# A change to a kernel

A Trainium2 kernel in raw Bass. Each change is traced through the code before it is run; then its result is given, and at the end why.

## The inputs

From the reference program:

~~~python
D_MODEL = 2048
BATCH = 1
SEQ = 256
DEPTH = 2
D_MIX = D_MODEL
EPS = 1e-6
SWA_HEAD_DIM = 64
SWA_HEADS = D_MIX // 2 // SWA_HEAD_DIM
SWA_KV_HEADS = 4
SWA_GROUP = SWA_HEADS // SWA_KV_HEADS
SWA_WIDTH = SWA_HEADS * SWA_HEAD_DIM
SWA_KV_WIDTH = SWA_KV_HEADS * SWA_HEAD_DIM
WINDOW = 128
ROT_DIM = SWA_HEAD_DIM // 4
ROPE_THETA = 500000.0
SG_WIDTH = D_MIX // 4
SG_GROUPS = 8
SG_GROUP_DIM = SG_WIDTH // SG_GROUPS
SG_CHUNK = 128
GLA_HEADS = 4
GLA_WIDTH = D_MIX // 4
GLA_DV = GLA_WIDTH // GLA_HEADS
GLA_DK = GLA_DV // 2
GLA_KEY_WIDTH = GLA_HEADS * GLA_DK
GLA_GATE_RANK = 16
GLA_GATE_TAU = 16.0
GLA_CHUNK = 64
IN_SIZES = (SWA_WIDTH, SWA_KV_WIDTH, SWA_KV_WIDTH,
            SG_WIDTH, SG_WIDTH,
            GLA_KEY_WIDTH, GLA_KEY_WIDTH, GLA_WIDTH,
            GLA_GATE_RANK,
            D_MIX)
IN_PROJ_WIDTH = SWA_WIDTH + 2 * SWA_KV_WIDTH + 2 * SG_WIDTH + 2 * GLA_KEY_WIDTH + GLA_WIDTH + GLA_GATE_RANK + D_MIX
CHUNK = 64
Q_BLOCK = 128
HA = 8
HB = 4
def setup_inputs(seed=0):
    out = dict(first_inputs(seed))
    for name, value in second_inputs(seed + 1).items():
        if name != "x":
            out[name + "_2"] = value
    return out
def setup_inputs(seed=0):
    import zlib
    import numpy as np
    out = dict(_drawn_inputs(seed))
    spreads = {}
    factors = {'swa_sinks': 7.861,
     'sg_ln_g': 6.328,
     'sg_ln_b': 8.0,
     'gla_b_gate': 3.141,
     'gla_norm_g': 2.973,
     'attn_norm_2': 3.655,
     'q_a_norm_2': 8.0,
     'kv_a_norm_2': 8.0,
     'lambda_q1_2': 7.929,
     'lambda_q2_2': 3.064,
     'lambda_k2_2': 3.648,
     'diff_subln_2': 5.616,
     'rel_bias_2': 7.268,
     'final_norm_2': 2.797}
    for name, (base, spread) in spreads.items():
        noise = np.random.default_rng([zlib.crc32(name.encode()), seed]).standard_normal(out[name].shape)
        drawn = base * np.exp(spread * noise) if base else spread * noise
        out[name] = __import__('jax').numpy.asarray(drawn.astype(out[name].dtype))
    for name, factor in factors.items():
        out[name] = (out[name] * factor).astype(out[name].dtype)
    return out
~~~

## The kernel

This version passes the check below. Parts that the changes do not touch are left out, as marked.

~~~python
from contextlib import ExitStack
import itertools
import math
import numpy as np
import concourse.bass as bass
from concourse import mybir
F32 = mybir.dt.float32
F32R = mybir.dt.float32r
I32 = mybir.dt.int32
ACT = mybir.ActivationFunctionType
ALU = mybir.AluOpType
AX = mybir.AxisListType
P = 128
TOK = 2
# ... lines 15 to 28 left out
COLS = 512
LINE = 512
HD = 64
QH, KVH = 16, 4
# ... lines 33 to 35 left out
GH, GDK, GDV, RANK = 4, 64, 128, 16
LEVELS = 7
# ... lines 38 to 49 left out
for _name, _n in (("ident", 128), ("inv_freq", HALF), ("ones", 128), ("swa", 256), ("chunk", 256), ("tril", 128),
# ... lines 51 to 53 left out
CONST_W = _at
CONST_FIRST = CONST_COLS["ones"][0]
def constants():
    q = np.arange(P)[:, None]
    k = np.arange(2 * P)[None, :]
    c = np.zeros((P, CONST_W), np.float32)
    def put(name, v):
        a, n = CONST_COLS[name]
        c[:, a:a + n] = v
    put("ident", np.eye(P))
    put("ones", 1.0)
    dist = q + P - k
    put("swa", np.where((dist >= 0) & (dist < P), 0.0, -BIG))
    put("chunk", np.where(k // 64 <= (q + P) // 64, 0.0, -BIG))
    put("tril", (q <= np.arange(P)[None, :]))
    f1 = np.float32(500000.0) ** (-(np.arange(HALF, dtype=np.float32) * np.float32(2.0 / 16)))
    put("inv_freq", f1[None, :])
    f2 = np.float32(10000.0) ** (-np.arange(32, dtype=np.float32) / np.float32(32))
    ang = np.arange(2 * P, dtype=np.float32)[:, None] * f2[None, :]
    lay = lambda v: v.reshape(2, P, 32).transpose(1, 0, 2).reshape(P, 64)
    put("cos2", lay(np.cos(ang.astype(np.float64))))
# ... lines 75 to 81 stand in the diff
        lv.append((s // b == late // b) & (s % b < b // 2))
    levels = np.concatenate([m.astype(np.int32) for m in lv], axis=1)
    slopes = (2.0 ** (-8.0 * (np.arange(4, dtype=np.float32) + 1.0) / 4)).astype(np.float32)
    d2 = np.abs(q + P - k).astype(np.float32)
    ok = k // 64 <= (q + P) // 64
    diff = np.concatenate([np.where(ok, -sl * d2, -BIG).astype(np.float32) for sl in slopes], axis=1)
    return c, levels, diff
def band():
    q, k = np.arange(P)[:, None], np.arange(2 * P)[None, :]
    return np.clip(q - k + 191, 0, REL - 1)
class Tally:
    def __init__(self):
        self.n = {}
    def __call__(self, sem, by=1):
        self.n[sem.name] = self.n.get(sem.name, 0) + by
        return self.n[sem.name]
    def so_far(self, sem):
        return self.n.get(sem.name, 0)
QUARTERS = 4
QC = KC // QUARTERS
def weight_products():
# ... lines 103 to 112 left out
    for l in range(DEPTH):
# ... lines 114 to 120 left out
        for name, k0, cnt in (("oa", 0, 8), ("ob", 8, 4), ("oc", 12, 4)):
# ... lines 122 to 146 left out
        self.groups = [(k, min(per, chunks - k)) for k in range(0, chunks, per)]
    def steps(self):
        tiles, groups = range(self.tiles), range(len(self.groups))
# ... lines 150 to 170 left out
def build(nc, io):
    ctx = ExitStack()
    with ctx:
# ... lines 174 to 192 left out
        K = {n: cst[:, a:a + w] for n, (a, w) in CONST_COLS.items()}
        ident = K["ident"]
# ... lines 195 to 208 left out
        x = sb("x", [P, TOK, D])
        hT_at = cursor[0]
        hT_both = sb("hT_both", [P, KC, 2, 2 * P], F32R)
        hT_hi, hT_lo = hT_both[:, :, 0], hT_both[:, :, 1]
        raw = sb("raw", [P, RAW_SLOTS, GROUP])
        ring_end = cursor[0]
        w_lo = at("w_lo", [P, RAW_SLOTS, GROUP], F32R, ring_end - 4 * RAW_SLOTS * GROUP)
        def blocks(slot, cnt, width):
            return slot[:, 0:cnt * width].rearrange("p (c n) -> p c n", n=width)
        w_hi = sb("w_hi", [P, SPLIT_SLOTS, GROUP], F32R)
        def hi_blocks(slot, cnt, width):
            pitch = (width + 3) // 4 * 4
            return blocks(w_hi[:, slot], cnt, pitch)[:, :, 0:width]
        hf = sb("hf", [P, 2, 2, 2 * P])
        work_at = cursor[0]
        A1 = Area(work_at)
        proj = A1("proj", [P, TOK, W1])
        sinks = A1("sinks", [P, DEPTH, QH])
        gnorm = A1("gnorm", [P, DEPTH, GDV])
        gup = A1("gup", [RANK, DEPTH, GH * GDK])
# ... lines 229 to 235 stand in the diff
        keys2 = [v[:].rearrange("p k n -> p (k n)") for v in (glx, glb)]
        rotation_tmp = [v[:, i, 0:(QH + KVH) * HALF] for v in (glx, glb) for i in range(2)]
        A1g = Area(A1.end)
        probs = A1("probs", [P, 2, COLS + 8])
        probsT = A1("probsT", [P, 2, COLS])
        gle = A1g("gle", [P, 2, 2, 2 * P])
        glf = A1g("glf", [P, 2, 2, 2 * P])
        A1k = Area(A1.end)
        q1T = A1("q1T", [P, QH // 2, 2 * P])
        k1T = A1("k1T", [P, KVH, 2 * P])
        probs_last = A1("probs_last", [P, COLS + 8])
        sgln = hf[:].rearrange("p a c n -> p a (c n)")
        ones_row = q1T[0:1, 0, 0:P]
        gq = A1k("gq", [P, 2, 2, 2 * P])
        gk = A1k("gk", [P, 2, 2 * P])
        qlev = [proj[:, i, C_SV:C_CQ].rearrange("p (v k n) -> p v k n", v=2, k=2) for i in range(2)]
        klev = [proj[:, i, C_K:C_SU].rearrange("p (k n) -> p k n", k=2) for i in range(2)]
        pairs = A1k("pairs", [P, 3, COLS])
        cgT = pairs[0:RANK, 2, 0:2 * P]
        probs_more = proj[:, 1, C_Z + 2 * COLS:C_Z + 3 * COLS + 8]
        raw_more = A1("raw_more", [P, MORE_SLOTS, GROUP])
        w_lo_more = at("w_lo_more", [P, MORE_SLOTS, GROUP], F32R, A1.end - 4 * MORE_SLOTS * GROUP)
# ... lines 258 to 262 left out
        oc = gle[:, :, :, :].rearrange("p a b n -> p (a b n)")
# ... lines 264 to 318 left out
        for area, end in ((A1, nc.sbuf_usable_end), (A2, nc.sbuf_usable_end), (A2m, nc.sbuf_usable_end),
                          (A1k, A1.end), (A2v, kv_at + 4 * 2 * HA * VA)):
            assert area.end <= end, (area.start, area.end, end)
        ps = ctx.enter_context(nc.psum_tensor("ps", [P, 8, COLS], F32))
# ... lines 323 to 325 left out
        class S:
# ... lines 327 to 342 left out
            act_bank_filled = sem("act_bank_filled")
            act_bank_drained = sem("act_bank_drained")
            dve_bank_filled = sem("dve_bank_filled")
# ... lines 346 to 352 left out
            var_ready = sem("var_ready")
            rstd_ready = sem("rstd_ready")
            rotated = sem("rotated")
            neg_max_ready = sem("neg_max_ready")
# ... lines 357 to 363 left out
            gla_padded = sem("gla_padded")
# ... lines 365 to 419 left out
        def plan(*parts, mods=()):
# ... lines 421 to 431 left out
            for step, (_, _, times) in enumerate(steps):
                L = state["L"] + step
                for _ in range(times):
                    if mods:
                        mods_at.setdefault(L, []).append(mod_group(*mods.pop(0)))
                while loaded <= min(step + AHEAD, len(steps) - 1):
                    job, q, _ = steps[loaded]
# ... lines 439 to 455 left out
        def product(name, lhs, **how):
            _, _, _, chunks, col0, ncols, width = shapes[name]
# ... lines 458 to 467 left out
        for l in range(DEPTH):
            parts += [(job, ()) for job in (
# ... lines 470 to 472 left out
                *[product(f"{name}{l}", hT, lhs0=k0, evac="dve") for name, k0 in (("oa", 0), ("ob", 8), ("oc", 12))],
# ... lines 474 to 479 left out
        slots, uses, before = [], [], []
# ... lines 481 to 484 left out
        for G in range(len(loads)):
            count = [count for first, count in changes if first <= G or first == changes[0][0]][-1]
            s = slots[-1] + 1 if G and slots[-1] + 1 < count else 0
            before.append(last_use.get(s))
            uses.append(uses[last_use[s]] + 1 if s in last_use else 1)
            slots.append(s)
            last_use[s] = G
        def raw_at(G):
            s = slots[G]
            return raw[:, s] if s < RAW_SLOTS else raw_more[:, s - RAW_SLOTS]
        def raw_pair_at(G):
            s = slots[G]
            v = raw[:, s:s + 2] if s < RAW_SLOTS else raw_more[:, s - RAW_SLOTS:s - RAW_SLOTS + 2]
            return v.rearrange("p s n -> p (s n)")
        def lo_at(G):
            s = slots[G]
            return w_lo[:, s] if s < RAW_SLOTS else w_lo_more[:, s - RAW_SLOTS]
        def landed(eng, G):
            eng.wait_ge(raw_landed[slots[G]], 16 * uses[G])
        def each_group(jobs_):
# ... lines 505 to 510 stand in the diff
                at.setdefault(L, []).append((jobs[name], first + b))
        def after(name, *steps):
            return [jobs[name].L + k for k in steps]
        for name in ("ina0", "in1", "c20"):
            lead(name, *after(name, 0), at=lead_first)
        lead("ina0", *after("ina0", 0), first=1)
        lead("in1", *after("in1", 0, 5, 8, 11, 14, 17, 20), first=1)
        lead("c20", *after("c20", 0, 1, 2, 3, 4, 5, 6), first=1)
        for q, name in enumerate(("inb0", "inc0", "ind0")):
            lead(name, *after(name, -2, -1), first=2 * q + 2)
        for l in range(DEPTH):
            lead(f"out{l}", *after(f"out{l}", -5, -4, -3, -2, -1, 0, 3, 4))
            lead(f"uqn{l}", *after(f"uqn{l}", -3, -2))
            lead(f"oa{l}", *after(f"oa{l}", -4, -3, -2, -1))
            lead(f"ob{l}", *after(f"ob{l}", -4, -3), first=4)
            lead(f"oc{l}", *after(f"oc{l}", -4, -3), first=6)
            lead(f"up{l}0", *after(f"up{l}0", -4, -3, -2, -1, 0, 1, 2, 3))
        lead("c21", *after("c21", -4, -3, -2, -1, 1, 2, 3, 4))
        led = {job.name for at in (lead_first, lead_at) for steps in at.values() for job, _ in steps}
        y_at = {L: (l, k) for l in range(DEPTH) for k, L in enumerate(after(f"out{l}", -9, -5, 1))}
# ... lines 531 to 555 left out
        def take(steps, k):
            for _ in range(k):
                next(steps)
        def finish(steps):
            for _ in steps:
# ... lines 561 to 586 left out
        class Mixer:
# ... lines 588 to 596 left out
            def e(self, g):
                t, hs = self.groups[g]
                width = (t + 1) * P + (1 if self is swa else 0)
# ... lines 600 to 606 left out
        def repeat(ap, times):
            return ap.unsqueeze(1).broadcast_to([ap.shape[0], times, ap.shape[-1]])
# ... lines 609 to 622 left out
        swa = Mixer(QH, HD, HD ** -0.5, (probs[:, 0], probs[:, 1], probs_more, probs_last), probsT, halved=True)
        swa.half_q = lambda h: q1T[:, h // 2]
        swa.half_k = lambda h: k1T[:, h // (QH // KVH)]
        swa.v = lambda h, kk: proj[:, kk, C_V + (h // 4) * HD:C_V + (h // 4 + 1) * HD]
        swa.prep = head_pairs(proj, C_Q, P, P, QH // 2, q1T)
        swa.prep += [([(0, P, flat(k1T[:, h:h + 2]))], [keys2[t][:, (h + a) * P:(h + a + 1) * P] for a in range(2) for t in range(TOK)])
                     for h in range(0, KVH, 2)]
        swa.masks = lambda t, hs: [(0, len(hs), repeat(K["swa"][:, (1 - t) * P:], len(hs)))]
        swa.out = lambda t, hs: proj[:, t, C_Q:C_Q + QH * HD].rearrange("p (h d) -> p h d", d=HD)[:, hs[0]:hs[-1] + 1:2]
# ... lines 632 to 641 left out
        mla.masks = lambda t, hs: [(0, len(hs), repeat(K["chunk"][:, (1 - t) * P:], len(hs)))]
# ... lines 643 to 660 left out
        def halves_of(v, lev):
            b = v.rearrange("p k (b n) -> p (k b) n", n=2 ** lev)
            return b[:, :, 0:2 ** lev // 2], b[:, :, 2 ** lev // 2:]
        def early(v, lev, all_of_it=False):
            if lev > LEVELS:
                return v[:, :, 0:P]
            return v if all_of_it else halves_of(v, lev)[0]
        GLA_SLOTS = 3 + LEVELS + 1 + 3
# ... lines 669 to 692 left out
        def x_complete(eng, l, half):
            if half == 1:
                eng.wait_ge(S.dve_evacuated, jobs[f"oc{l}"].E + 4)
            elif l:
# ... lines 697 to 700 left out
        def _(sp):
# ... lines 702 to 717 left out
        def _(pool):
# ... lines 719 to 724 left out
            pool.memset(minus_half[:], -0.5).then_inc(S.pool_step, 1)
            pool.wait_ge(S.pool_step, 1)
            pool.dma_start(stat[:, 32:34].bitcast(I32), io["positions"]).then_inc(S.positions_landed, 16)
            rsqrt(2)
            pool.wait_ge(S.group_multiplied, jobs["ind0"].L)
            for dst, src in ((cst[:, CONST_FIRST:], io["const"][:, CONST_FIRST:]), (cols2[:], io["cols2"]),
                             (sinks[:], io["swa_sinks"].partition_broadcast(P)),
                             (gnorm[:], io["gla_norm_g"].partition_broadcast(P)),
                             (gup[:], io["gla_w_gate_up"].rearrange("l r n -> r l n")),
                             (levels[:], io["levels"])):
                pool.dma_start(dst, src).then_inc(S.small_landed, 16)
            for l in range(DEPTH):
                if l:
                    rsqrt(1, 1)
                    pool.wait_ge(S.rstd_ready, n.so_far(S.var_ready))
                    pool.wait_ge(S.x_ready, 4 * l)
                pool.wait_ge(S.lhs_ready, KC // 2 * (2 * l + 1))
                pool.dma_start(sgln[:, 0], io["sg_ln_g"][l].partition_broadcast(P)).then_inc(S.norm_rows_landed, 16)
                pool.dma_start(sgln[:, 1], io["sg_ln_b"][l].partition_broadcast(P)).then_inc(S.norm_rows_landed, 16)
                if l == 0:
# ... lines 745 to 750 stand in the diff
                rsqrt(1, 0)
                if l == 0:
                    rsqrt(1, 1)
                    rsqrt(1, 0)
                else:
                    rsqrt(1, 1)
            for l in range(DEPTH):
                x_complete(pool, l, 0)
                pool.dma_start(lam4[:], io["lambdas"][l].partition_broadcast(P)).then_inc(S.rows_landed, 16)
                pool.dma_start(bias_d[:], io["diff_bias"].rearrange("p (h k) -> p h k", h=4)).then_inc(S.rows_landed, 16)
                rsqrt(2)
                rsqrt(4, 4)
                pool.wait_ge(S.mla_done, l + 1)
                pool.dma_start(bias_c[:], io["rel"][l]).then_inc(S.rows_landed, 16)
                pool.dma_start(subln[:], io["diff_subln_2"][l].partition_broadcast(P)).then_inc(S.rows_landed, 16)
                rsqrt(8)
                rsqrt(2)
            pool.wait_ge(S.group_multiplied, jobs["down11"].L + 2 * len(jobs["down11"].groups))
            pool.dma_start(frow[:], io["final_norm_2"].partition_broadcast(P)).then_inc(S.rows_landed, 16)
            rsqrt(1, 0)
            rsqrt(1, 1)
        @block.scalar
        def _(act):
            n = Tally()
            def link(ins):
                ins.then_inc(S.act_step, 1)
                act.wait_ge(S.act_step, n(S.act_step))
# ... lines 778 to 794 left out
            def evacuate(job, i):
# ... lines 796 to 820 left out
                for t in range(TOK):
# ... lines 822 to 826 left out
                    elif kind == "uqr":
                        dst = qr[:, t]
                    elif kind == "uv":
# ... lines 830 to 837 left out
            def split_bank(dst, b, scale=None, bias=None, layer=None):
                act.wait_ge(S.act_bank_filled, n(S.act_bank_filled))
# ... lines 840 to 844 left out
                src = ps[:, 6 + (n.so_far(S.act_bank_filled) - 1) % 2]
                if scale is None:
                    act.activation(hf[:, u % 2].rearrange("p c n -> p (c n)"), src, ACT.Copy).then_inc(S.act_bank_drained, 1)
                    act.wait_ge(S.act_bank_drained, n.so_far(S.act_bank_filled))
                else:
                    for c in range(2):
# ... lines 851 to 854 left out
                        a.then_inc(S.act_bank_drained if c else S.act_step, 1)
                    act.wait_ge(S.act_step, n(S.act_step))
                    act.wait_ge(S.act_bank_drained, n.so_far(S.act_bank_filled))
# ... lines 858 to 899 left out
            def x_squares(t):
                for half in range(2):
                    act.wait_ge(S.x_ready, 2 * t + half + 1)
                    act.activation(q1T[:, 0:4].rearrange("p h n -> p (h n)"), x[:, t, half * GROUP:(half + 1) * GROUP],
                                   ACT.Square, accum_out=stat[:, 16 + 4 * t + half:17 + 4 * t + half]
# ... lines 905 to 912 left out
            def split(job, b):
# ... lines 914 to 916 left out
                elif job.kind == "c2":
# ... lines 918 to 920 left out
                elif job.kind == "uqn":
                    split_bank(cT_hi, b, cols2[:, l, 32:36])
                elif job.kind == "up":
# ... lines 924 to 928 left out
            def wide():
                prev = None
                for job, i, j, L, splits in ahead(order):
# ... lines 932 to 938 left out
                    elif job.tail > 1 and i == job.tiles - 1 and j >= len(job.groups) - TOK:
# ... lines 940 to 973 left out
            def bank_copy(dst, width=COLS, scale=1.0):
                parts_copy([(0, dst.shape[0], dst)], width, scale)
            def parts_copy(parts, width=COLS, scale=1.0):
                act.wait_ge(S.act_bank_filled, n(S.act_bank_filled))
                b = 6 + (n.so_far(S.act_bank_filled) - 1) % 2
# ... lines 979 to 983 left out
                a.then_inc(S.act_bank_drained, 1)
            def attention(m, l):
# ... lines 986 to 989 left out
                if m.halved:
                    for s in range(0, len(m.groups) + 2, 2):
                        for g in m.joined(s - 2):
                            bank_copy(m.turned(g))
# ... lines 994 to 998 left out
                for s in range(len(m.groups) + m.lags[l]):
                    g = s - m.lags[l] + 1
                    if 0 <= g < len(m.groups):
                        bank_copy(m.probsT[:, g % 2])
# ... lines 1003 to 1005 left out
            def exponentials(m, g):
                hs, r = m.groups[g][1], g % 4
                act.wait_ge(S.neg_max_ready, n(S.neg_max_ready))
                for j in range(len(hs)):
                    e = m.e(g)[:, j]
                    a = act.activation(e, e, ACT.Exp, bias=smax[:, r, j:j + 1], accum_out=ssum[:, r, j:j + 1])
                    if j < len(hs) - 1:
                        link(a)
                a.then_inc(S.probs_ready, 1)
            f = lambda ap: ap.rearrange("p k n -> p (k n)")
            def gla(l):
                bank_copy(cgT, 2 * P)
                parts_copy([(0, GDK, gq[0:GDK, 0]), (GDK, P, gq[GDK:P, 1])], scale=GDK ** -0.5)
                yield
                bank_copy(gk[:].rearrange("p k n -> p (k n)"))
                act.wait_ge(S.gla_logits, l + 1)
                link(act.activation(f(gle[:, 0]), f(gle[:, 0]), ACT.Exp, scale=-1.0))
                act.activation(f(gle[:, 0]), f(gle[:, 0]), ACT.Ln, bias=K["ones"][:, 0:1]).then_inc(S.gla_ln, 1)
                yield
                yield
                for lev in range(1, LEVELS + 2):
                    act.wait_ge(S.gla_dist, n(S.gla_dist))
                    if lev >= 3:
# ... lines 1029 to 1036 stand in the diff
                    yield
                local = attention(swa, l)
                next(local)
                yield
                next(local)
                if l == 0:
                    d = jobs["ind0"]
                    act.wait_ge(S.dve_evacuated, d.E + 6)
                    u = proj[:, :, C_SU:C_CQ]
                    act.activation(u, u, ACT.Gelu_apprx_tanh).then_inc(S.gelu_ready, 1)
                yield
                next(local)
                if l == 0:
                    act.wait_ge(S.group_multiplied, d.L + d.tiles * len(d.groups))
                    for t in range(TOK):
                        a = act.activation(proj[:, t, d.turns * d.width:C_Z], ps[:, bank(d, d.turns, t), 0:d.width], ACT.Copy)
                    a.then_inc(S.pinned_copied, 1)
                yield
                yield from local
                for _ in range(spatial_slots(l)):
                    yield
# ... lines 1058 to 1101 left out
            for l in range(DEPTH):
                c2, oc_, up = (jobs[name] for name in (f"c2{l}", f"oc{l}", f"up{l}0"))
# ... lines 1104 to 1113 left out
                act.wait_ge(S.act_step, n.so_far(S.act_step))
# ... lines 1115 to 1132 left out
        def _(dve):
            n = Tally()
            def link(ins):
                ins.then_inc(S.dve_step, 1)
                dve.wait_ge(S.dve_step, n(S.dve_step))
# ... lines 1138 to 1169 left out
            def take_parts(job, p, k):
# ... lines 1171 to 1178 left out
                if k == 1:
# ... lines 1180 to 1183 left out
                    dve.wait_ge(S.dve_step, n.so_far(S.dve_step))
# ... lines 1185 to 1201 left out
            def tail(job, t):
# ... lines 1203 to 1207 left out
                if job.kind == "out":
# ... lines 1209 to 1223 left out
                    else:
                        for half in range(2):
                            update(t, slice(half * GROUP, (half + 1) * GROUP))
# ... lines 1227 to 1239 left out
            def closing(job):
# ... lines 1241 to 1256 left out
                for half in range(2):
                    update(1, slice(half * GROUP, (half + 1) * GROUP)).then_inc(S.x_ready, 1)
# ... lines 1259 to 1334 left out
            def dve_bank():
                u = n(S.dve_bank_filled)
                dve.wait_ge(S.dve_bank_filled, u)
                return 4 + (u - 1) % 2
            def drained(ins):
                ins.then_inc(S.dve_bank_drained, 1)
                dve.wait_ge(S.dve_bank_drained, n(S.dve_bank_drained))
# ... lines 1342 to 1374 left out
            def wide():
                prev = None
                ended = []
                for job, i, j, L, splits in ahead(order):
# ... lines 1379 to 1402 left out
                    if prev and (j == (0 if prev[0].kind in ("ob", "oc") else min(2 if job.kind == "out" else 1, last)) or job.swept):
# ... lines 1404 to 1429 left out
            def split_bank(job, b):
                dst_hi, dst_lo = job.lhs
                dve.wait_ge(S.lhs_hi, n(S.lhs_hi))
                u_ = n.so_far(S.lhs_hi) - 1
# ... lines 1434 to 1449 left out
            def rstd():
                dve.wait_ge(S.rstd_ready, n.so_far(S.var_ready))
            def rotate(heads_at, cos, sin, half, tmp, out_at=None):
                t1, t2 = heads_at(0, half), heads_at(half, 2 * half)
# ... lines 1454 to 1459 left out
                dve.tensor_tensor(out_at(0, half), a, b, ALU.subtract)
                return dve.tensor_tensor(out_at(half, 2 * half), c, d, ALU.add)
            def attention(m, l, meanwhile=()):
# ... lines 1463 to 1469 left out
                if m.halved:
                    for s_ in range(0, len(m.groups) + 2, 2):
# ... lines 1472 to 1479 left out
                        elif s_:
# ... lines 1481 to 1491 left out
            def softmax(m, l, g):
# ... lines 1493 to 1495 left out
                b = dve_bank()
                s = ps[:, b].rearrange("p (h k) -> p h k", h=nh)
                e = m.e(g)
                if m is swa:
                    dve.tensor_copy(e[:, :, nk:nk + 1], sinks[:, l, hs[0]:hs[-1] + 1:2].unsqueeze(2))
                for j0, j1, mask in m.masks(t, hs):
                    a = dve.scalar_tensor_tensor(out=e[:, j0:j1, 0:nk], in0=s[:, j0:j1], scalar=m.scale, in1=mask,
# ... lines 1503 to 1505 left out
                drained(a)
                a = dve.tensor_reduce(smax[:, r, 0:nh], e, AX.X, ALU.max, negate=True)
                a.then_inc(S.neg_max_ready, 1)
            def out(m, g):
                t, hs = m.groups[g]
                nh, r = len(hs), g % 4
                b = dve_bank()
# ... lines 1513 to 1515 left out
                drained(dve.tensor_tensor(m.out(t, hs), o, spread(rec, m.dv), ALU.mult))
            def join(g):
# ... lines 1518 to 1520 left out
                dve.wait_ge(S.probs_ready, n.so_far(S.probs_ready))
# ... lines 1522 to 1528 left out
            def difference_out(g):
# ... lines 1530 to 1532 left out
                drained(dve.tensor_copy(o, ps[:, dve_bank(), 0:nh * P].rearrange("p (h d) -> p h d", h=nh)))
            def rotation1(l):
# ... lines 1535 to 1540 left out
                for t in range(TOK):
                    qk = proj[:, t, 0:heads * HD].rearrange("p (h d) -> p h d", d=HD)
                    cos, sin = repeat(cs1[:, 0, t], heads), repeat(cs1[:, 1, t], heads)
# ... lines 1544 to 1575 left out
            def spatial_mask(l):
                dve.wait_ge(S.rows_landed, rows_value(1, l))
                dve.tensor_tensor(sgwT[:], sgwT[:], repeat(K["tril"], SGG), ALU.mult).then_inc(S.spatial_masked, 1)
            def spatial(l):
# ... lines 1580 to 1590 left out
                for half in range(2):
                    b = dve_bank()
                    for j in range(4):
                        g = 4 * half + j
# ... lines 1595 to 1599 left out
                    drained(a)
                yield
            def dist(lev):
                e = gle[:, lev % 2]
                if lev <= LEVELS:
                    n_b = 2 ** lev
                    (g0, g1), (e0, e1) = halves_of(glb[:], lev), halves_of(e, lev)
                    mid = g0[:, :, n_b // 2 - 1:n_b // 2].broadcast_to([P, 4 * P // n_b, n_b // 2])
                    dve.tensor_tensor(e0, g0, mid, ALU.subtract)
                    dve.tensor_tensor(e1, mid, g1, ALU.subtract).then_inc(S.gla_dist, 1)
                else:
                    dve.tensor_tensor(e[:, :, 0:P], glb[:, :, 0:P],
                                      glb[:, :, P - 1:P].broadcast_to([P, 2, P]), ALU.subtract)
                    dve.tensor_scalar(e[:, :, P:2 * P], glb[:, :, P:2 * P], -1.0, None, ALU.mult).then_inc(S.gla_dist, 1)
            def scaled(lev):
                q, e, o = gq[:], glf[:, lev % 2], qlev[lev % 2]
                if lev <= LEVELS:
                    half = 2 ** lev // 2
                    q = q.rearrange("p v k (b n) -> p v (k b) n", n=2 * half)[:, :, :, half:]
                    o = o.rearrange("p v k (b n) -> p v (k b) n", n=half)
                    e = halves_of(e, lev)[1]
                else:
                    q, e = q[:, :, :, P:2 * P], e[:, :, P:2 * P]
                e = e.unsqueeze(1).broadcast_to([P, 2, e.shape[1], e.shape[2]])
                dve.tensor_tensor(o, q, e, ALU.mult)
# ... lines 1625 to 1646 stand in the diff
                link(dve.tensor_scalar(glx[:, 0], ps[:, b, 0:2 * P], cols1[:, l, 72:73], None, ALU.add))
# ... lines 1648 to 1656 stand in the diff
                for kt in range(2):
                    for t in range(TOK):
                        s = slice(t * P, (t + 1) * P)
                        link(dve.tensor_tensor_scan(glb[:, kt, s], K["ones"], glx[:, kt, s], 0.0, ALU.mult, ALU.add))
                dist(1)
                dist(2)
                consume(0)
                yield
                for lev in range(1, LEVELS + 2):
                    dve.wait_ge(S.gla_factor, n(S.gla_factor))
                    scaled(lev)
                    if lev + 2 <= LEVELS + 1:
                        dist(lev + 2)
# ... lines 1670 to 1680 stand in the diff
                yield
                rstd()
                for t in range(TOK):
                    y = proj[:, t, C_CV:C_CV + COLS].rearrange("p (h d) -> p h d", h=GH)
                    link(dve.tensor_tensor(y, oc[:, t * COLS:(t + 1) * COLS].rearrange("p (h d) -> p h d", h=GH),
                                           spread(stat[:, 8 + 4 * t:12 + 4 * t], GDV), ALU.mult))
                    link(dve.tensor_tensor(y, y, repeat(gnorm[:, l], GH), ALU.mult))
                yield
            def mixers1(l):
                if l:
                    yield from rotation1(l)
                    yield
                else:
                    dve.wait_ge(S.small_landed, 16 * 6)
                    yield
                yield from attention(swa, l, () if l else spatial_norm(l))
                yield from spatial(l)
                yield from gla(l)
            def mla_steps(l):
                dve.wait_ge(S.rows_landed, rows_value(2, l, "first"))
                link(dve.tensor_tensor(lamt[:], lam4[:, 0:2], lam4[:, 2:4], ALU.mult))
# ... lines 1702 to 1704 left out
                for t in range(TOK):
                    q = qr[:, t].rearrange("p (h d) -> p h d", h=HA)
                    cos, sin = K["cos2"][:, 32 * t:32 * t + 32], K["sin2"][:, 32 * t:32 * t + 32]
                    link(rotate(lambda a, b: q[:, :, a:b], repeat(cos, HA), repeat(sin, HA), 32,
# ... lines 1709 to 1712 left out
                    a = dve.tensor_copy(k_rope[:, t], repeat(kr, 2))
# ... lines 1714 to 1719 left out
            def dif_steps(l, lam_init):
# ... lines 1721 to 1731 left out
                for t in range(TOK):
                    link(dve.tensor_tensor(yd[t], yd[t], spread(stat[:, 8 + 4 * t:12 + 4 * t], P), ALU.mult))
                    dve.scalar_tensor_tensor(out=yd[t], in0=yd[t], scalar=1.0 - lam_init, in1=repeat(subln[:], 4),
                                             op0=ALU.mult, op1=ALU.mult).then_inc(S.yd_ready, 1)
                yield
            def chk_steps(l):
                dve.wait_ge(S.rows_landed, rows_value(2, l))
                link(dve.tensor_tensor(bias_c[:], bias_c[:], repeat(K["chunk"], 4), ALU.add))
# ... lines 1740 to 1743 left out
            link(dve.tensor_copy(stat[:, 34:36], stat[:, 32:34].bitcast(I32)))
# ... lines 1745 to 1822 left out
        def _(pe):
            n = Tally()
            def act_bank():
                u = n(S.act_bank_filled) - 1
                if u >= 2:
                    pe.wait_ge(S.act_bank_drained, u - 1)
                return 6 + u % 2
            def dve_bank():
                u = n(S.dve_bank_filled) - 1
                if u >= 2:
                    pe.wait_ge(S.dve_bank_drained, u - 1)
                return 4 + u % 2
            def dve_done():
                pe.wait_ge(S.dve_bank_drained, n.so_far(S.dve_bank_filled))
            def transposes(sources, rows=P):
                b = act_bank()
                for j, s in enumerate(sources):
                    mm = pe.transpose(ps[0:rows, b, j * P:(j + 1) * P], s, ident)
                mm.then_inc(S.act_bank_filled, 1)
            def multiply(job, i, j, L, led_to):
# ... lines 1843 to 1845 left out
                elif j == 0 and T >= 2 and not pinned(job, i):
# ... lines 1847 to 1871 left out
                mm = group_product(job, i, j, L, (0,), led_to)
                if j == len(job.groups) - 1:
                    mm.then_inc(S.first_token, 1)
                    for back in reversed(range(job.tail)):
                        group_product(job, i, j - back, L - back, (1,)).then_inc(S.group_multiplied, 1)
            def group_product(job, i, j, L, tokens, led_to=None):
# ... lines 1878 to 1897 left out
                for c, t, o in terms:
                    mm = pe.matmul(o, rows(lo, c, t), wh[:, c], start=False, stop=stop and c == cnt - 1)
                return mm
            def seven_products(job, p, j, L):
                h, q = int(job.name[-1]), quad_at[L]
                first, last = j == min(job.quads[p]), j == max(job.quads[p])
                if first:
                    dve_done()
                    pe.wait_ge(S.act_bank_drained, n.so_far(S.act_bank_filled))
# ... lines 1907 to 1927 left out
                for o, a, w, _, own in plain:
                    pe.matmul(o, a[0], w, start=own and first, stop=False)
                pe.wait_ge(S.group_read, group_at[L] + 1)
                for o, a, _, w, own in plain:
                    pe.matmul(o, a[0], w, start=False, stop=False)
                for o, a, w, _, own in plain:
                    mm = pe.matmul(o, a[1], w, start=False, stop=own and last)
                mm.then_inc(S.group_multiplied, 2)
                pe.wait_ge(S.combos_rounded, q + 1)
                for o, a, w, _, own in mixed:
                    pe.matmul(o, a[0], w, start=own and first, stop=False)
                pe.wait_ge(S.combos_split, q + 1)
                for o, a, _, w, own in mixed:
                    pe.matmul(o, a[0], w, start=False, stop=False)
                for o, a, w, _, own in mixed:
                    mm = pe.matmul(o, a[1], w, start=False, stop=own and last)
                mm.then_inc(S.combos_multiplied, 1)
# ... lines 1945 to 1954 left out
            def low_turned(job, i, j, L):
# ... lines 1956 to 1958 left out
                for c in range(cnt):
                    for f in range(2):
                        mm = pe.matmul(ps[:, bank(job, i, f), 0:2 * P], wl[:, c, f * P:(f + 1) * P], hT_hi[:, k0 + c],
                                       start=False, stop=k0 + c == job.chunks - 1)
                return mm
            def heads_product(job, i, j, L, led_to):
# ... lines 1965 to 1982 left out
                for c, h, o in terms:
                    mm = pe.matmul(o, wh[:, c, h * P:(h + 1) * P], cT_lo[:, at0 + c], start=False,
                                   stop=stop and c == cnt - 1 and h % 2 == 1)
                return mm
            def lead_chunk(job, c, t):
# ... lines 1988 to 1998 left out
                if job.kind == "oc":
                    return proj2[:, t, C_QC + (c - 12) * P:C_QC + (c - 11) * P]
                return xn[:, t, n_]
            def busy(times):
                for _ in range(times):
                    pe.matmul(ps[:, 4, 0:P], ident, ident, start=True, stop=True)
            def busy_until(job):
# ... lines 2006 to 2008 left out
                elif job.name == "in1":
# ... lines 2010 to 2012 left out
                elif job.name == "c20":
                    dve_done()
                    busy(10)
            def turn(job, b):
# ... lines 2017 to 2019 left out
                elif kind in ("ina", "in"):
                    pe.wait_ge(S.xn_ready, 4 * l + b // 2 + 1)
                elif kind == "c2" and l == 0:
                    pe.wait_ge(S.x_ready, 4 * (DEPTH - 1) + b // 2 + 1)
                elif kind in ("c2", "up"):
                    if kind == "c2":
                        pe.wait_ge(S.parts_drained, superpairs["down01", 1] + 1)
                    last = jobs[f"down{l - 1}1" if kind == "c2" else f"oc{l}"]
                    pe.wait_ge(S.dve_evacuated, last.E + b // 2 + 1)
                elif kind == "uqn":
                    pe.wait_ge(S.c_scaled, 4 * (l + 1))
                elif kind == "oa":
                    pe.wait_ge(S.mla_done, l + 1)
                elif kind == "ob":
                    pe.wait_ge(S.yd_ready, TOK * (l + 1))
                elif kind == "oc":
                    dve_done()
                transposes([lead_chunk(job, c, t) for c in (2 * b, 2 * b + 1) for t in range(TOK)])
            def fills():
                for job, i, j, L in each_group(order):
# ... lines 2040 to 2046 left out
                    elif L == 0:
# ... lines 2048 to 2065 left out
            def attention(m, l):
                for i, (_, sources) in enumerate(m.prep):
# ... lines 2068 to 2070 left out
                    prepared = n.so_far(S.act_bank_filled)
                    if i % 2 or i == len(m.prep) - 1:
                        yield
                if m.halved:
                    for s in range(0, len(m.groups) + 2, 2):
                        if s == 0:
                            pe.wait_ge(S.act_bank_drained, prepared)
# ... lines 2078 to 2087 left out
                        copied = n.so_far(S.act_bank_filled)
                        yield
                        for g in m.joined(s - 2):
                            pe.wait_ge(S.act_bank_drained, copied if m is dif else copied - 1 + g % 2)
# ... lines 2092 to 2094 left out
                for s in range(len(m.groups) + m.lags[l]):
                    if s < len(m.groups):
                        t, hs = m.groups[s]
                        nk = (t + 1) * P
                        if s == 0:
                            pe.wait_ge(S.act_bank_drained, prepared)
                        b = dve_bank()
                        o = ps[:, b, 0:len(hs) * nk].rearrange("p (h k) -> p h k", k=nk)
                        for j, w, q, k, first, last in m.scores(t, hs):
                            mm = pe.matmul(o[:, j:j + w], q, k, start=first, stop=last)
                        mm.then_inc(S.dve_bank_filled, 1)
                    copied = n.so_far(S.act_bank_filled)
# ... lines 2107 to 2111 left out
                    if g >= 0:
                        pe.wait_ge(S.act_bank_drained, copied)
                        times_values(m, g)
                    yield
            def half_scores(m, g):
                t, hs = m.groups[g]
                nk = (t + 1) * P
                banks = [dve_bank(), dve_bank()]
                for a, j, q, k in half_heads(m, t, hs):
                    mm = pe.matmul(ps[:, banks[a], j * nk:(j + 1) * nk], q, k, start=j == 0 or m is not mla, stop=m is not mla)
                    if j == len(hs) - 1 and m is not mla:
                        mm.then_inc(S.dve_bank_filled, 1)
                for a in range(2) if m is mla else ():
                    for j, h in enumerate(m.groups[g + a][1]):
                        q, k = mla.full(t, h)
                        mm = pe.matmul(ps[:, banks[a], j * nk:(j + 1) * nk], q, k, start=False, stop=j == len(hs) - 1)
                    mm.then_inc(S.dve_bank_filled, 1)
# ... lines 2129 to 2131 left out
            def times_values(m, g):
                t, hs = m.groups[g]
                b = dve_bank()
                for j, h in enumerate(hs):
                    for kk in range(t + 1):
                        i = j * (t + 1) + kk
                        mm = pe.matmul(ps[:, b, j * m.dv:(j + 1) * m.dv], m.turned(g)[:, i * P:(i + 1) * P],
                                       m.v(h, kk), start=kk == 0, stop=kk == t)
                mm.then_inc(S.dve_bank_filled, 1)
            def spatial(l):
                for _ in range(spatial_slots(l) - 1):
# ... lines 2143 to 2146 left out
                for half in range(2):
                    b = dve_bank()
                    for j in range(4):
                        g = 4 * half + j
                        mm = pe.matmul(ps[:, b, j * P:(j + 1) * P].rearrange("p (n c) -> p n c", n=TOK), sgwT[:, g],
                                       proj[:, :, C_SV + g * SGD:C_SV + (g + 1) * SGD], start=True, stop=True)
                    mm.then_inc(S.dve_bank_filled, 1)
                yield
            def gla(l):
# ... lines 2156 to 2161 left out
                prepared = n.so_far(S.act_bank_filled)
                yield
                pe.wait_ge(S.act_bank_drained, prepared)
                transposes([proj[:, t, C_CK + kt * P:C_CK + (kt + 1) * P] for kt in range(2) for t in range(TOK)])
                prepared = n.so_far(S.act_bank_filled)
                b = dve_bank()
                for kt in range(2):
                    mm = pe.matmul(ps[:, b, kt * 2 * P:(kt + 1) * 2 * P], gup[:, l, kt * P:(kt + 1) * P], cgT,
                                   start=True, stop=True)
                mm.then_inc(S.dve_bank_filled, 1)
                yield
                def level(lev):
                    if lev == 0:
                        for t in range(TOK):
                            b = dve_bank()
                            n_ = slice(t * P, (t + 1) * P)
                            for kt in range(2):
                                mm = pe.matmul(ps[:, b, kt * 2 * P:(kt + 1) * 2 * P].rearrange("p (v n) -> p v n", v=2),
                                               gk[:, kt, n_], gq[:, :, kt, n_], start=True, stop=True)
                            mm.then_inc(S.dve_bank_filled, 1)
# ... lines 2182 to 2188 stand in the diff
                            at = (t * 2 + kt) * 2 * width
# ... lines 2190 to 2198 stand in the diff
                for lev in range(1, LEVELS + 2):
# ... lines 2200 to 2214 stand in the diff
                yield
                if l:
                    yield
                if l == 0:
                    pe.wait_ge(S.small_landed, 16 * 6)
                pe.wait_ge(S.rotated, n(S.rotated))
                yield from attention(swa, l)
                yield from spatial(l)
                yield from gla(l)
            def mla_steps(l):
                yield
                yield
                pe.wait_ge(S.act_evacuated, jobs[f"uv{l}"].E + 2)
                yield from attention(mla, l)
            def dif_steps(l):
                pe.wait_ge(S.act_evacuated, jobs[f"rest2{l}"].E + 2)
                yield from attention(dif, l)
                yield
                yield
            def chk_steps(l):
                pe.wait_ge(S.act_evacuated, jobs[f"rest2{l}"].E + 5)
# ... lines 2236 to 2239 left out
            for k in range(4):
                mm = pe.matmul(ps[:, k], ones_row, c_row[0:1, k // 2, k % 2 * COLS:(k % 2 + 1) * COLS], start=True, stop=True)
            mm.then_inc(S.c_spread, 1)
# ... lines 2243 to 2255 left out
def kernel(**inputs):
# ... lines 2257 to 2260 left out
    const, levels, diff = constants()
# ... lines 2262 to 2275 left out
    arrays["const"], arrays["levels"], arrays["diff_bias"] = const, levels, diff
# ... lines 2277 to 2285 left out
~~~

## The check

Each version is built for the chip and then run in the instruction-level simulator with its race detector on. The run must end, and the outputs must be finite and agree with the reference within bounds. A version can fail by a data race, a semaphore race, a deadlock, NaN or inf, wrong values, a read of memory that it has not written, or a refusal by the build. The simulator fills memory that was never written with NaN and refuses most reads of bytes that still belong to an earlier tile.

## Change 1, to the kernel above

~~~diff
--- before.py
+++ after.py
@@ -75,7 +75,7 @@
     put("sin2", lay(np.sin(ang.astype(np.float64))))
     s = np.arange(P)[:, None]
     t = np.arange(P)[None, :]
-    lv = [s == t]
+    lv = []
     for n in range(1, LEVELS + 1):
         b = 2 ** n
         late = np.nonzero(np.arange(P) % b >= b // 2)[0][None, :]
@@ -229,7 +229,7 @@
         hcol = A1("hcol", [P, KC])
         gcol = A1("gcol", [P, KC])
         c_row = A1("c_row", [P, 2, GROUP])
-        levels = A1("levels", [P, P + LEVELS * P // 2], I32)
+        levels = A1("levels", [P, LEVELS * P // 2], I32)
         sgwT = at("sgwT", [P, SGG, P], F32, A1.end)
         glx = A1("glx", [P, 2, 2 * P])
         glb = A1("glb", [P, 2, 2 * P])
@@ -505,6 +505,7 @@
             for job in jobs_:
                 for q, (i, j) in enumerate(job.steps()):
                     yield job, i, j, job.L + q
+        oc_copied = {}
         lead_first, lead_at = {}, {}
         def lead(name, *steps, first=0, at=lead_at):
             for b, L in enumerate(steps):
@@ -745,6 +746,10 @@
                     rsqrt(2)
                 pool.wait_ge(S.neg_max_ready, len(swa.groups) * l + 1)
                 pool.dma_start(sgwT[:], io["sg_wT"][l]).then_inc(S.rows_landed, 16)
+                pool.wait_ge(S.neg_max_ready, len(swa.groups) * (l + 1))
+                pool.memset(gq[GDK:P, 0], 0.0).then_inc(S.gla_padded, 1)
+                pool.memset(gq[0:GDK, 1], 0.0).then_inc(S.gla_padded, 1)
+                pool.wait_ge(S.gla_padded, 2 * (l + 1))
                 if l:
                     rsqrt(2)
                 rsqrt(8)
@@ -1029,8 +1034,13 @@
                         act.wait_ge(S.gla_scaled, l * (LEVELS + 1) + lev - 2)
                     act.activation(f(glf[:, lev % 2]), f(gle[:, lev % 2]), ACT.Exp, scale=-1.0 / 16).then_inc(S.gla_factor, 1)
                     yield
-                for _ in range(3):
-                    yield
+                bank_copy(pairs[:, 2])
+                yield
+                for t in range(TOK):
+                    bank_copy(oc[:, t * COLS:(t + 1) * COLS])
+                oc_copied[l] = n.so_far(S.act_bank_filled)
+                yield
+                yield
             def mixers1(l):
                 yield
                 if l:
@@ -1625,22 +1635,18 @@
                 k, e, g = (early(v, lev, lev <= 2) for v in (klev[lev % 2], glf[:, lev % 2], gk[:]))
                 dve.tensor_tensor(k, e, g, ALU.mult).then_inc(S.gla_scaled, 1)
             def consume(lev):
-                if lev > LEVELS:
-                    b = dve_bank()
-                    drained(dve.tensor_copy(pairs[:, 2], ps[:, b]))
-                elif lev:
+                if lev:
                     half = 2 ** lev // 2
                     b = dve_bank()
                     late = pairs[:, 0:2].rearrange("p t (h b n) -> p (t h) b n", h=GH, n=2 * half)[:, :, :, half:]
-                    mask = levels[:, P + (lev - 1) * P // 2:P + lev * P // 2].rearrange("p (b n) -> p b n", n=half)
+                    mask = levels[:, (lev - 1) * P // 2:lev * P // 2].rearrange("p (b n) -> p b n", n=half)
                     drained(dve.copy_predicated(late, mask.unsqueeze(1).broadcast_to([P, 2 * GH, P // 2 // half, half]),
                                                 ps[:, b].rearrange("p (g b n) -> p g b n", g=2 * GH, n=half)))
                 else:
                     for t in range(TOK):
                         b = dve_bank()
-                        drained(dve.copy_predicated(pairs[:, t].rearrange("p (h n) -> p h n", h=GH),
-                                                    repeat(levels[:, 0:P], GH),
-                                                    ps[:, b].rearrange("p (h n) -> p h n", h=GH)))
+                        drained(dve.tensor_tensor(pairs[:, t].rearrange("p (h n) -> p h n", h=GH),
+                                                  ps[:, b].rearrange("p (h n) -> p h n", h=GH), repeat(ident, GH), ALU.mult))
             def gla(l):
                 yield
                 b = dve_bank()
@@ -1648,9 +1654,6 @@
                 drained(dve.tensor_scalar(glx[:, 1], ps[:, b, 2 * P:4 * P], cols1[:, l, 73:74], None, ALU.add))
                 dve.scalar_tensor_tensor(out=gle[:, 0], in0=glx[:], scalar=-1.0, in1=glx[:], op0=ALU.mult, op1=ALU.max
                                          ).then_inc(S.gla_logits, 1)
-                dve.memset(gq[GDK:P, 0], 0.0)
-                dve.memset(gq[0:GDK, 1], 0.0).then_inc(S.gla_padded, 1)
-                link(dve.memset(pairs[:, 0:2], 0.0))
                 yield
                 dve.wait_ge(S.gla_ln, l + 1)
                 link(dve.scalar_tensor_tensor(out=glx[:], in0=glx[:], scalar=0.0, in1=gle[:, 0], op0=ALU.min, op1=ALU.subtract))
@@ -1670,11 +1673,8 @@
                     if lev >= 2:
                         consume(lev - 1)
                     yield
-                consume(LEVELS + 1)
-                yield
-                for t in range(TOK):
-                    b = dve_bank()
-                    drained(dve.tensor_copy(oc[:, t * COLS:(t + 1) * COLS], ps[:, b]))
+                yield
+                dve.wait_ge(S.act_bank_drained, oc_copied[l])
                 link(dve.tensor_tensor(osq, oc, oc, ALU.mult))
                 link(dve.tensor_reduce(stat[:, 0:8], osq.rearrange("p (h d) -> p h d", h=8), AX.X, ALU.add))
                 variance([(0, 8, GDV)])
@@ -2182,7 +2182,7 @@
                         return
                     pe.wait_ge(S.gla_scaled, n(S.gla_scaled))
                     q, k = qlev[lev % 2], klev[lev % 2]
-                    b = dve_bank()
+                    b, filled = (act_bank(), S.act_bank_filled) if lev > LEVELS else (dve_bank(), S.dve_bank_filled)
                     tiles, width = (TOK, P // 2) if lev <= LEVELS else (1, P)
                     for t in range(tiles):
                         for kt in range(2):
@@ -2190,9 +2190,9 @@
                             mm = pe.matmul(ps[:, b, at:at + 2 * width].rearrange("p (v n) -> p v n", v=2),
                                            k[:, kt, t * P:(t + 1) * P], q[:, :, kt, t * width:(t + 1) * width],
                                            start=True, stop=True)
-                    mm.then_inc(S.dve_bank_filled, 1)
+                    mm.then_inc(filled, 1)
                 pe.wait_ge(S.act_bank_drained, prepared)
-                pe.wait_ge(S.gla_padded, l + 1)
+                pe.wait_ge(S.gla_padded, 2 * (l + 1))
                 level(0)
                 yield
                 yield
@@ -2200,15 +2200,16 @@
                     level(lev)
                     yield
                 dve_done()
+                pe.wait_ge(S.act_bank_drained, n.so_far(S.act_bank_filled))
                 for t in range(TOK):
-                    b = dve_bank()
+                    b = act_bank()
                     terms = [(0, 0)] if t == 0 else [(1, 1), (2, 0)]
                     for h in range(GH):
                         for a, (i, sv) in enumerate(terms):
                             mm = pe.matmul(ps[:, b, h * P:(h + 1) * P], pairs[:, i, h * P:(h + 1) * P],
                                            proj[:, sv, C_CV + h * P:C_CV + (h + 1) * P],
                                            start=a == 0, stop=a == len(terms) - 1)
-                    mm.then_inc(S.dve_bank_filled, 1)
+                    mm.then_inc(S.act_bank_filled, 1)
                 yield
                 yield
             def mixers1(l):
~~~

### Trace

1. The hunks in order.
- `constants`: drops the diagonal mask. `levels` goes from 576 to 448 columns on the host.
- `levels` in A1 shrinks to [128, 448] I32, so later A1 buffers move down 512 bytes.
- New Python dict `oc_copied`.
- Pool: waits on `neg_max_ready`, does two memsets of `gq` that each increment `gla_padded`, then waits on it.
- ACT `gla`: `bank_copy` into `pairs[:, 2]` and into `oc`, from banks 6/7 with `act_bank_filled` and `act_bank_drained`. Records `oc_copied[l]`.
- DVE `consume`: last-level branch removed, mask offset moved, level 0 becomes a `tensor_tensor` multiply by `ident`.
- DVE `gla`: memsets of `gq` and `pairs[:, 0:2]` removed, with one `gla_padded` increment and one `link`.
- DVE tail: the copies are replaced by a wait on `act_bank_drained`.
- PE `level`: level 8 goes to an ACT bank. `gla_padded` target is 2(l+1).
- PE output products: a new wait, ACT banks, `act_bank_filled`.

2. Mask columns. Level 1 reads 0:64 and level 7 reads 384:448, which is the new width. The host concatenates seven [128, 64] masks, 448 columns, so shape and DMA agree.

3. Level 0. `dve.tensor_tensor(pairs[:, t]..., ps[:, b]..., repeat(ident, GH), ALU.mult)` has one PSUM input and one SBUF input, all fp32 [128, 4, 128]. The Trainium skill, PSUM page, allows a VectorE instruction at most one PSUM tensor input, and this has one. It writes all 512 columns of `pairs[:, t]` for t = 0, 1, giving the diagonal and zeros elsewhere, so the removed memset is replaced. The two kt matmuls fill the whole bank with finite scores, so no NaN is multiplied by zero. `drained` waits for each write, which orders the later `copy_predicated`.

4. What do the padded bytes alias? `A1k = Area(A1.end)` is taken just before `q1T`. `gq` is 2·2·256·4 = 4096 bytes per partition and `q1T` is 8·256·4 = 8192. So `gq[:, 0]` is `q1T[:, 0:2]` and `gq[:, 1]` is `q1T[:, 2:4]`. `gk` occupies bytes 4096 to 6144. `pairs` occupies 6144 to 12288, over the tail of `q1T` and all of `k1T`.

5. Do the Pool memsets follow PE's reads of `q1T`? Pool waits for `neg_max_ready >= len(swa.groups)·(l+1)`. `softmax` increments once per group, on the `tensor_reduce` that follows `dve_bank()` and `drained(a)`. `dve_bank_filled` is attached to score matmuls, and the Trainium skill, TensorE page, states that matmuls start and end in program order. The last group's maximum therefore follows every swa score matmul of the layer. The Mixer 2 attentions run in a later `for l` loop, as Pool's second loop shows, so the counts in this phase are swa's alone: G for l = 0, 2G for l = 1. ACT's copies into `q1T` precede those scores through `pe.wait_ge(S.act_bank_drained, prepared)`.

6. Other users of those bytes. `x_squares` writes `q1T[:, 0:4]` on ACT and waits on `x_ready`, which comes from the out projection and so after GLA. Its call site is left out. Any call before the attention precedes ACT's prep copies. `ones_row` is read at the start of PE. ACT's `parts_copy` writes `gq[0:GDK, 0]` and `gq[GDK:P, 1]`, and Pool writes the complementary partition halves, so the two writers share no byte. The two memsets are disjoint from each other, and both targets are SBUF.

7. `gla_padded`. Layer 0 gives increments 1 and 2 and PE waits for 2. Layer 1 gives 3 and 4 and PE waits for 4. No wait stands at an odd value. Layer 1's increments come after Pool's own wait for 2, so exactly those two increments meet each wait.

8. Can Pool's new wait deadlock? After it come `if l: rsqrt(2)` and `rsqrt(8)`. For l = 0, `spatial_norm` runs inside DVE's attention, and its `rsqrt(2)` is issued before both `neg_max_ready` waits, so DVE gets it in time. For l = 1, attention is given `()` as `meanwhile`, so the norm and its `rsqrt(2)` belong to `spatial(l)`, after attention. The body of `spatial` is left out, but the printed call shows no dependence of softmax on it. The `sgwT` DMA is issued before the new wait. No cycle appears.

9. Slot counts. Before the change ACT yielded three times after the level loop. It now does copy, yield, copies, yield, yield, which is still three. DVE keeps yield, variance, yield, `rstd`, yield. Before the loop ACT yields three times, DVE twice, and PE at least four times (after the first transposes, after the gate matmul, twice after `level(0)`). PE's level(lev) therefore falls about one slot after the DVE and ACT step for lev. PE's level(8) lands in the slot where ACT does `bank_copy(pairs[:, 2])`, the same slot as the removed `consume(LEVELS + 1)`. The output products land in the slot of ACT's `oc` copies and DVE's wait. Lines 2156 to 2161 and the interleaving driver are left out. The new ACT-bank uses sit in matching slots on both engines.

10. The DVE bank tally. In the loop, `if lev >= 2: consume(lev - 1)` covers levels 1 to 7. PE now takes `dve_bank()` for level 0 twice and levels 1 to 7. Three uses are removed on each side.

11. The ACT bank tally. Let the level 8 fill be number U. ACT waits for filled ≥ U, reads bank 6+(U−1)%2, and drains to U. PE's `act_bank()` picks 6+u%2 with u = U−1, the same bank. PE then runs `dve_done()` and waits for `act_bank_drained >= so_far(filled)`, which is at least U, before reading `pairs[:, 2]`. The two output fills alternate banks. The second waits for drained up to the fill before the first, which is already met. Level 8 writes at = kt·256 with width 256, so all 512 columns are filled.

12. `pairs[:, 2]` also holds `cgT`. PE read `cgT` in the gate matmul, earlier in program order than fill U, so ACT's overwrite follows that read. In the next layer, ACT's writes to these bytes wait on later fills, which follow the output matmuls.

13. `oc` is `gle`, the riskiest new write. DVE's last writes are `dist(7)` and `dist(8)`, issued at lev 5 and 6, and ACT waited on `gla_dist` for each. ACT's own Exp reads of `gle` increment `gla_factor`. DVE waits on that before `scaled(8)`, PE waits on `gla_scaled` before level 8, and ACT waits on the fill. The chain orders every read and write of `gle` before the copy.

14. The read of `oc`. `oc_copied[l]` is set while the ACT block is traced, and that block is defined above the DVE block. DVE waits for drained ≥ `oc_copied[l]` before `osq`. All increments of that semaphore come from ACT, whose queue is strict FIFO per the Trainium skill, PSUM page, so the value means both copies. The removed `drained` calls also ordered earlier DVE work, but `consume(7)` still ends in `drained`, after `scaled(8)`. In layer 1, DVE rewrites `gle[:, 0]` after its linked reads of `oc`.

15. Weighing. No fault is found on the printed lines. The riskiest accesses are the Pool memsets over `q1T`, closed by `pool.wait_ge(S.neg_max_ready, len(swa.groups) * (l + 1))`, and ACT's write of `oc`, closed by the chain in step 13. The remaining risk is in the unprinted interleaving and in `spatial`. The version is expected to pass.

Verdict before the run: it passes the check (chance of passing: 80 in 100).

### Result

The version passed the check. It also gave the right result on a Trainium2 chip.

## Why change 1 passed

A near version failed with a data race:

~~~text
RaceCondition: Serialization hazard (Pool instruction with Q7 core 0 writing SBUF partitions 64-79 then Pool instruction with Q7 core 4 writing SBUF partitions 64-79): the earlier instruction is Pool instruction #30 and engine Pool is only synchronized with Pool instructions through #26 when the current instruction issues; two Q7 cores both reading, or both writing, the same 16 SBUF partitions at the same time can corrupt data and hang the Pool engine (seen on trn2 hardware). Make the Pool engine wait for the earlier instruction's completion before it issues the current one.
Earlier instruction:
[cut]
~~~

From that version to this one:

~~~diff
--- before.py
+++ after.py
@@ -750,4 +750,5 @@
                 pool.memset(gq[GDK:P, 0], 0.0).then_inc(S.gla_padded, 1)
                 pool.memset(gq[0:GDK, 1], 0.0).then_inc(S.gla_padded, 1)
+                pool.wait_ge(S.gla_padded, 2 * (l + 1))
                 if l:
                     rsqrt(2)
~~~

The weak place is the Pool queue after the two new memsets. The message states the rule: two Q7 cores both reading, or both writing, the same 16 SBUF partitions at once can corrupt data and hang Pool, so the later instruction must wait for the earlier one's completion. The Trainium skill, GPSIMD Engine Reference, says that consecutive Pool instructions are no barrier between cores, but it names only stale reads. The write-write form comes from the message alone.

`pool.wait_ge(S.gla_padded, 2 * (l + 1))` holds Pool until both memsets have completed, at 2 and then 4. The near version lacks only that line, so in layer 1 the next `rsqrt` (body left out) can issue behind unfinished memsets.

The message has core 0 writing partitions 64-79, then core 4 writing them. The pair is cut. The earlier instruction is likely `pool.memset(gq[GDK:P, 0], 0.0)`, which starts at partition 64, and the later one is likely a full-height write in `rsqrt`.

Both versions hold the same memsets with no wait between them; they cover partitions 64-127 and 0-63, so they share no partition. The near version on a chip: not run.

The trace in hindsight. The pass was reached without seeing the real hazard. Step 7 counted `gla_padded` correctly (2, then 4) but treated Pool's own wait only as a guard on semaphore counts. Steps 6 and 8 never tested the memsets against the following `rsqrt` on the same engine; step 6 checked bytes, while the message's rule goes by partitions and Q7 cores. Steps 5, 11 and 13 closed the cross-engine risks. Step 9 holds one false count: DVE's `gla` yields three times before the level loop (at its top, after the `gla_logits` increment, and after `consume(0)`), not twice; the slot match that the step concludes needs three, so it still holds. Steps 6, 8 and 9 rested on left-out lines: the `x_squares` call site, the body of `spatial`, and the interleaving driver. The pass settles those doubts for this version: no deadlock, and matching bank tallies.

To carry over. When a write over a partial partition range, such as `gq[GDK:P, 0]`, moves to the Pool queue, check the next Pool instruction in which a different Q7 core writes the same partitions, even at other bytes, and look for a Pool wait that shows the first one's completion, or an explicit drain, between them.
